# A change to a kernel

A Trainium2 kernel in Tile. Each change is traced through the code before it is run; then its result is given, and at the end why.

## The inputs

From the reference program:

~~~python
D_MODEL = 2048
BATCH = 1
SEQ = 256
DEPTH = 1
ATTN_HEADS = 8
HEAD_DIM = 128
ATTN_WIDTH = ATTN_HEADS * HEAD_DIM
CONV_WIDTH = D_MODEL // 2
CONV_K = 3
MOBA_BLOCK = 256
MOBA_TOP_K = 3
QUERY_CHUNK = 64
D_FF = 4 * D_MODEL
PLE_DIM = 256
RMS_EPS = 1e-6
IN_SIZES = (ATTN_WIDTH, ATTN_WIDTH, ATTN_WIDTH, CONV_WIDTH, CONV_WIDTH, CONV_WIDTH, D_MODEL, D_MODEL)
IN_COLS = sum(IN_SIZES)
kernel_name = 'hybrid_moba_shortconv_block'
_drawn_inputs = setup_inputs
def setup_inputs(seed: int = 0) -> dict:
    key = jax.random.key(seed)
    ks = jax.random.split(key, 16)
    f32 = jnp.float32
    def nrm(k, shape, scale):
        return jax.random.normal(k, shape, f32) * scale
    def gain(k, shape):
        return 1.0 + 0.05 * jax.random.normal(k, shape, f32)
    return {
        'x': nrm(ks[0], (BATCH, SEQ, D_MODEL), 1.0),
        'p': nrm(ks[1], (DEPTH, BATCH, SEQ, PLE_DIM), 1.0),
        'g_mix': gain(ks[2], (DEPTH, D_MODEL)),
        'w_in': nrm(ks[3], (DEPTH, D_MODEL, IN_COLS), D_MODEL ** -0.5),
        'g_q': gain(ks[4], (DEPTH, HEAD_DIM)),
        'g_k': gain(ks[5], (DEPTH, HEAD_DIM)),
        'w_conv': nrm(ks[6], (DEPTH, CONV_K, CONV_WIDTH), CONV_K ** -0.5),
        'w_attn_out': nrm(ks[7], (DEPTH, ATTN_WIDTH, D_MODEL), ATTN_WIDTH ** -0.5),
        'w_conv_out': nrm(ks[8], (DEPTH, CONV_WIDTH, D_MODEL), CONV_WIDTH ** -0.5),
        'w_o': nrm(ks[9], (DEPTH, D_MODEL, D_MODEL), D_MODEL ** -0.5),
        'g_mlp': gain(ks[10], (DEPTH, D_MODEL)),
        'w_up': nrm(ks[11], (DEPTH, D_MODEL, D_FF), D_MODEL ** -0.5),
        'w_down': nrm(ks[12], (DEPTH, D_FF, D_MODEL), D_FF ** -0.5),
        'g_ple': gain(ks[13], (DEPTH, D_MODEL)),
        'w_ple_gate': nrm(ks[14], (DEPTH, D_MODEL, D_MODEL), D_MODEL ** -0.5),
        'w_ple_proj': nrm(ks[15], (DEPTH, PLE_DIM, D_MODEL), PLE_DIM ** -0.5),
    }
def setup_inputs(seed=0):
    import zlib
    import numpy as np
    out = dict(_drawn_inputs(seed))
    spreads = {}
    factors = {'g_q': 8.0, 'g_k': 8.0, 'g_ple': 23.076}
    for name, (base, spread) in spreads.items():
        noise = np.random.default_rng([zlib.crc32(name.encode()), seed]).standard_normal(out[name].shape)
        drawn = base * np.exp(spread * noise) if base else spread * noise
        out[name] = __import__('jax').numpy.asarray(drawn.astype(out[name].dtype))
    for name, factor in factors.items():
        out[name] = (out[name] * factor).astype(out[name].dtype)
    return out
~~~

## The kernel

This version passes the check below.

~~~python
from contextlib import ExitStack
import concourse.bass as bass
import concourse.tile as tile
from concourse import mybir
from concourse.masks import make_causal_mask, make_identity
from concourse._compat import with_exitstack
F32 = mybir.dt.float32
F32R = mybir.dt.float32r
AF = mybir.ActivationFunctionType
ALU = mybir.AluOpType
AX = mybir.AxisListType
PSUM = bass.MemoryType.PSUM
N_SLOT = 45
P = 128
S = 256
D = 2048
NT = S // P
HEADS = 8
HD = 128
CW = 512
KU = 4
UNIT = 2048
HALF = UNIT // 2
EPS = 1e-6
SCALE = HD ** -0.5
MASKED = -3.0e38
G_MIX, G_MLP, G_PLE, G_Q, G_K, W_CONV = 0, 16, 32, 48, 49, 50
N_VEC = W_CONV + 24
@with_exitstack
def hybrid_block_kernel(ctx: ExitStack, tc: tile.TileContext, ins: dict, out: bass.AP):
    nc = tc.nc
    const = ctx.enter_context(tc.tile_pool(name="const", bufs=1))
    wp = ctx.enter_context(tc.tile_pool(name="wp", bufs=7))
    bp = ctx.enter_context(tc.tile_pool(name="bp", bufs=N_SLOT))
    sm = ctx.enter_context(tc.tile_pool(name="sm", bufs=2))
    pp = ctx.enter_context(tc.tile_pool(name="pp", bufs=1, space=PSUM))
    dram = ctx.enter_context(tc.tile_pool(name="dram", bufs=1, space=bass.MemoryType.DRAM))
    def slot(shape, dtype, name):
        return bp.tile(shape, dtype, tag="slot", name=name)
    banks = {"acc": [0, 1, 2, 3, 4, 5], "tr": [6, 7]}
    def psum(kind, shape, name):
        i = banks[kind].pop(0)
        banks[kind].append(i)
        return pp.tile(shape, F32, tag=f"b{i}", name=name)
    def bank(name):
        return psum("acc", [P, CW], name)
    ordered = [False]
    def inorder(ins):
        return tc.keep_in_program_order(ins) if ordered[0] else ins
    def act(*args, **kw):
        return inorder(nc.scalar.activation(*args, **kw))
    def mm(*args, **kw):
        return inorder(nc.tensor.matmul(*args, **kw))
    def load(*args):
        return inorder(nc.sync.dma_start(*args))
    class vec_ops:
        def __getattr__(self, name):
            return lambda *args, **kw: inorder(getattr(nc.vector, name)(*args, **kw))
    dve = vec_ops()
    vec = const.tile([P, N_VEC], F32, name="vec")
    nc.scalar.dma_start(vec, ins["vec"])
    half = const.tile([P, 8], F32, name="half")
    dve.memset(half, -0.5)
    warm = const.tile([P, 8], F32, name="warm")
    act(warm, half, AF.Copy)
    ident = const.tile([P, P], F32, name="ident")
    make_identity(nc, ident)
    ones = const.tile([P, P], F32, name="ones")
    nc.gpsimd.memset(ones, 1.0)
    mask = const.tile([P, 3, P], F32, name="mask")
    make_causal_mask(nc, mask[:, 0, :], MASKED)
    nc.gpsimd.memset(mask[:, 1, :], 0.0)
    make_causal_mask(nc, mask[:, 2, :], MASKED)
    def col(i):
        return vec[:, i:i + 1]
    def rsqrt_mean(dst, sumsq, n, k):
        dve.tensor_scalar(dst, sumsq, 1.0 / n, EPS, op0=ALU.mult, op1=ALU.add)
        nc.gpsimd.tensor_tensor(dst, dst, half[:, :k], op=ALU.pow)
    def high(hi, src):
        act(hi, src, AF.Copy)
    def low(lo, src, hi):
        dve.tensor_sub(lo, src, hi.bitcast(F32))
    def split(hi, lo, src, gain=None):
        if gain is None:
            act(hi, src, AF.Copy)
            dve.tensor_sub(lo, src, hi.bitcast(F32))
        else:
            act(hi, src, AF.Copy, scale=gain)
            dve.scalar_tensor_tensor(lo, src, gain, hi.bitcast(F32), op0=ALU.mult, op1=ALU.subtract)
    def xsplit(xs, k, src, gain=None, room=None):
        x = slot([P, 2, S], F32R, "x") if room is None else room
        split(x[:, 0, :], x[:, 1, :], src, gain)
        xs[k] = x
    pending = []
    def run_pending(n):
        for _ in range(min(n, len(pending))):
            pending.pop(0)()
    def split_half(raw, step=HALF, between=None):
        hi = wp.tile([P, HALF], F32R, tag="hi", name="w_hi")
        lo = wp.tile([P, HALF], F32R, tag="lo", name="w_lo")
        for i in range(0, HALF, step):
            if between:
                between(i // step)
            split(hi[:, i:i + step], lo[:, i:i + step], raw[:, i:i + step])
        return hi, lo
    def load_unit(w):
        raw = wp.tile([P, UNIT], F32, tag="raw", name="raw", bufs=4)
        load(raw, w)
        return [split_half(raw[:, h * HALF:(h + 1) * HALF]) for h in range(2)]
    def load_half(w):
        raw = wp.tile([P, HALF], F32, tag="raw", name="raw", bufs=4)
        load(raw, w)
        return split_half(raw)
    def load_rows(w):
        raw = wp.tile([P, UNIT], F32, tag="raw", name="raw", bufs=4)
        load(raw.rearrange("p (n f) -> p n f", n=4), w.rearrange("n p f -> p n f"))
        src = raw.rearrange("p (n k m) -> p k n m", n=4, k=KU)
        halves = []
        for h in range(2):
            hi = wp.tile([P, HALF], F32R, tag="hi", name="w_hi")
            lo = wp.tile([P, HALF], F32R, tag="lo", name="w_lo")
            view = [t.rearrange("p (k n m) -> p k n m", n=4, k=2) for t in (hi, lo)]
            for j in range(2):
                split(view[0][:, j], view[1][:, j], src[:, 2 * h + j])
            halves.append((hi, lo))
        return halves
    def rows(units, xs, name, pops=1):
        nu = len(units)
        ps = [bank(f"ps_{name}_{t}") for t in range(NT)]
        for u, unit in enumerate(units):
            wt = unit()
            for j in range(KU):
                k = KU * u + j
                hi, lo = (p[:, (j % 2) * CW:(j % 2 + 1) * CW] for p in wt[j // 2])
                for t in range(NT):
                    xh, xl = (xs[k][:, i, t * P:(t + 1) * P] for i in range(2))
                    mm(ps[t], xh, hi, start=k == 0, stop=False)
                    mm(ps[t], xh, lo, start=False, stop=False)
                    mm(ps[t], xl, hi, start=False, stop=k == KU * nu - 1)
            run_pending(pops)
        return ps
    def qkv(c, loader=load_unit):
        return [lambda u=u: loader(ins["w_qkv"][c, u]) for u in range(4)]
    def tiles(wname, n, us=range(4)):
        w = ins[wname]
        return [lambda u=u: load_rows(w[n:n + 4, :, u * CW:(u + 1) * CW]) for u in us]
    def tile_of(wt, part, i):
        return wt[i // 8][part][:, (i % 8) * P:(i % 8 + 1) * P]
    def cols(wt, xs, name, at=0, nk=16, flush=None, ps=None):
        ps = bank(f"ps_{name}") if ps is None else ps
        def high(k):
            mm(ps, tile_of(wt, 0, at + k), xs[k].rearrange("p a s -> p (a s)"), start=k == 0, stop=k == nk - 1)
        for k in range(nk - 1):
            if k == flush:
                run_pending(len(pending))
            high(k)
        for k in range(nk):
            mm(ps[:, S:], tile_of(wt, 1, at + k), xs[k][:, 0, :], start=False, stop=False)
        high(nk - 1)
        return ps
    def summed(wt, xs, name, at=0, nk=16):
        ps = bank(f"ps_{name}")
        for k in range(nk):
            for part, i in ((0, 0), (0, 1), (1, 0)):
                mm(ps[:, :S], tile_of(wt, part, at + k), xs[k][:, i, :], start=(k, part, i) == (0, 0, 0), stop=k == nk - 1 and part == 1)
        return ps
    def total(dst, ps):
        act(dst, ps[:, S:], AF.Copy)
        dve.tensor_add(dst, ps[:, :S], dst)
    def temp(name):
        return sm.tile([P, S], F32, tag="temp", name=name, bufs=10)
    def square_sum(ss, i, src):
        if i == 0:
            act(ss, src, AF.Square)
        else:
            sq = sm.tile([P, 2, S], F32, tag="sq", name="sq", bufs=1)
            act(sq, src, AF.Square)
            dve.tensor_add(ss, ss, sq)
    def rstd_columns(ss, name):
        ps = psum("tr", [P, NT], f"ps_ss_{name}")
        for t in range(NT):
            for i in range(2):
                mm(ps[:, t:t + 1], ss[:, i, t * P:(t + 1) * P], ones[:, 0:1], start=i == 0, stop=i == 1)
        rstd = const.tile([P, NT], F32, name=f"rstd_{name}")
        rsqrt_mean(rstd, ps, D, NT)
        return rstd
    def rstd_rows(rstd, name):
        diag = slot([P, NT, P], F32, f"diag_{name}")
        for t in range(NT):
            dve.tensor_scalar_mul(diag[:, t, :], ident, rstd[:, t:t + 1])
        ps = psum("tr", [P, S], f"ps_rstd_{name}")
        mm(ps, ones, diag.rearrange("p t s -> p (t s)"), start=True, stop=True)
        row = const.tile([P, S], F32, name=f"rstd_row_{name}")
        act(row, ps, AF.Copy)
        return row
    xT, st0, xraw = {}, {}, {}
    ss0 = slot([P, 2, S], F32, "ss0")
    def load_first(w):
        raw = wp.tile([P, UNIT], F32, tag="raw", name="raw", bufs=4)
        at = len(xraw)
        for i in range(KU):
            load(raw[:, i * CW:(i + 1) * CW], w[:, i * CW:(i + 1) * CW])
            if i % 2 == 0:
                u = at + i // 2
                xraw[u] = slot([P, 2, S], F32, f"x_{u}")
                src = ins["xT"][u].rearrange("p (k s) -> p k s", s=S)
                if u == 0:
                    for k in range(2):
                        load(xraw[u][:, k, :], src[:, k, :])
                else:
                    load(xraw[u], src)
        def split_x(k):
            xsplit(xT, k, xraw[k // 2][:, k % 2, :], col(G_MIX + k))
        return [split_half(raw[:, h * HALF:(h + 1) * HALF], CW, lambda i: split_x(2 * (at + h) + i)) for h in range(2)]
    def x_stats():
        for u in range(8):
            pending.append(lambda u=u: square_sum(ss0, u, xraw[u]))
        pending.append(lambda: st0.update(col=rstd_columns(ss0, "mix")))
        pending.append(lambda: st0.update(row=rstd_rows(st0["col"], "mix")))
    qs, ks, vs = {}, {}, {}
    def tokens(ps, name):
        parts = []
        for t in range(NT):
            raw = slot([P, CW], F32, f"{name}_{t}")
            act(raw, ps[t], AF.Copy, scale=st0["col"][:, t:t + 1])
            parts.append(raw)
        return parts
    def qk_evac(ps, name):
        parts = tokens(ps, name)
        ssq = sm.tile([P, NT, 4], F32, tag="ssqh", name=f"ssq_{name}")
        for t in range(NT):
            junk = sm.tile([P, HD], F32, tag="junk", name="junk", bufs=1)
            for h in range(4):
                act(junk, parts[t][:, h * HD:(h + 1) * HD], AF.Square, accum_out=ssq[:, t, h:h + 1])
        rinv = sm.tile([P, NT, 4, 1], F32, tag="rinvh", name=f"rinv_{name}")
        rsqrt_mean(rinv.rearrange("p t h o -> p (t h o)"), ssq.rearrange("p t h -> p (t h)"), HD, NT * 4)
        for t in range(NT):
            heads = parts[t].rearrange("p (h d) -> p h d", d=HD)
            dve.tensor_mul(heads, heads, rinv[:, t].to_broadcast([P, 4, HD]))
        return parts
    attnT = {}
    def head(h):
        c, o = h // 4, (h % 4) * HD
        st = {}
        def qk_transpose():
            ps = psum("tr", [P, 2, S], f"tr_qk_{h}")
            for i, src in enumerate((qs[c], ks[c])):
                for t in range(NT):
                    nc.tensor.transpose(ps[:, i, t * P:(t + 1) * P], src[t][:, o:o + HD], ident)
            qk = slot([P, 2, S], F32, f"qkT_{h}")
            for i, g in enumerate((G_Q, G_K)):
                act(qk[:, i, :], ps[:, i, :], AF.Copy, scale=col(g))
            st["qk"] = qk
        def scores():
            qk = st["qk"]
            ps = psum("tr", [P, 3, P], f"ps_s_{h}")
            mm(ps[:, 0, :], qk[:, 0, :P], qk[:, 1, :P], start=True, stop=True)
            mm(ps[:, 1:3, :], qk[:, 0, P:], qk[:, 1, :], start=True, stop=True)
            s = slot([P, 3, P], F32, f"s_{h}")
            dve.scalar_tensor_tensor(s, ps, SCALE, mask, op0=ALU.mult, op1=ALU.add)
            nmax = sm.tile([P, NT], F32, tag="nmax", name=f"nmax_{h}")
            den = sm.tile([P, NT], F32, tag="den", name=f"den_{h}")
            for t, part in enumerate((s[:, 0, :], s[:, 1:3, :].rearrange("p a b -> p (a b)"))):
                dve.tensor_reduce(nmax[:, t:t + 1], part, axis=AX.X, op=ALU.max, negate=True)
                act(part, part, AF.Exp, bias=nmax[:, t:t + 1], accum_out=den[:, t:t + 1])
            dve.reciprocal(den, den)
            dve.tensor_scalar_mul(s[:, 0, :], s[:, 0, :], den[:, 0:1])
            dve.tensor_scalar_mul(s[:, 1:3, :], s[:, 1:3, :], den[:, 1:2])
            st["p"] = s
        def p_transpose():
            ps = psum("tr", [P, 3, P], f"tr_p_{h}")
            for i in range(3):
                nc.tensor.transpose(ps[:, i, :], st["p"][:, i, :], ident)
            pT = slot([P, 3, P], F32, f"pT_{h}")
            act(pT, ps, AF.Copy)
            st["pT"] = pT
        def values():
            pT = st["pT"]
            ps = psum("tr", [P, S], f"ps_o_{h}")
            mm(ps, vs[c][0][:, o:o + HD], pT[:, 0:2, :], start=True, stop=False)
            mm(ps[:, P:], vs[c][1][:, o:o + HD], pT[:, 2, :], start=False, stop=True)
            xsplit(attnT, h, ps)
        pending.extend((qk_transpose, scores, p_transpose, values))
    for c in range(2):
        if c == 0:
            ps_q = rows(qkv(0, load_first), xT, "q0")
            x_stats()
            ps_k = rows(qkv(2), xT, "k0", pops=3)
            qs[c], ks[c] = qk_evac(ps_q, "q0"), qk_evac(ps_k, "k0")
        else:
            qs[c] = qk_evac(rows(qkv(1), xT, "q1"), "q1")
            ks[c] = qk_evac(rows(qkv(3), xT, "k1"), "k1")
        vs[c] = tokens(rows(qkv(4 + c), xT, f"v{c}"), f"v{c}")
        for h in range(4 * c, 4 * c + 4):
            head(h)
    w_in = ins["w_in"]
    row0 = st0["row"]
    convT = {}
    for j in range(8):
        cc, cx, cb = temp("cc"), temp("cx"), temp("cb")
        for i, dst in ((1, cc), (2, cx), (0, cb)):
            total(dst, cols(load_unit(w_in[8 * i + j]), xT, f"conv{i}_{j}"))
            dve.tensor_mul(dst, dst, row0)
            run_pending(1)
        u = sm.tile([P, S + 2], F32, tag="u", name=f"u_{j}")
        nc.gpsimd.memset(u[:, 0:2], 0.0)
        dve.tensor_mul(u[:, 2:], cc, cx)
        y = temp("y")
        act(y, u[:, 2:], AF.Copy, scale=col(W_CONV + 16 + j))
        dve.scalar_tensor_tensor(y, u[:, 1:S + 1], col(W_CONV + 8 + j), y, op0=ALU.mult, op1=ALU.add)
        dve.scalar_tensor_tensor(y, u[:, 0:S], col(W_CONV + j), y, op0=ALU.mult, op1=ALU.add)
        dve.tensor_mul(y, y, cb)
        xsplit(convT, j, y)
    def transposed(n, src, done):
        ps = psum("tr", [P, 2, S], f"tr_{n}")
        for i in range(2):
            o = (n + i) % 4 * P
            for t in range(NT):
                nc.tensor.transpose(ps[:, i, t * P:(t + 1) * P], src[t][:, o:o + P], ident)
        done(n, ps)
    mT = {}
    def split_m(n, ps):
        room = wp.tile([P, 2, 2, S], F32R, tag="t", name="x_m", bufs=2) if n < 4 else None
        for i in range(2):
            xsplit(mT, n + i, ps[:, i, :], room=None if room is None else room[:, i])
    for c in range(4):
        gates = []
        for i in range(2):
            ps = rows(tiles("w_in", 24 + 16 * i + 4 * c), xT, f"g{i}_{c}", pops=2)
            g = [slot([P, CW], F32, f"g{i}_{c}_{t}") for t in range(NT)]
            for t in range(NT):
                act(g[t], ps[t], AF.Sigmoid, scale=st0["col"][:, t:t + 1])
            gates.append(g)
        run_pending(len(pending))
        for i, xs in enumerate((attnT, convT)):
            ps = rows(tiles("w_branch", 4 * c, range(2 * i, 2 * i + 2)), xs, f"y{i}_{c}")
            for t in range(NT):
                dve.tensor_mul(gates[i][t], ps[t], gates[i][t])
        for t in range(NT):
            dve.tensor_add(gates[0][t], gates[0][t], gates[1][t])
        for n in (4 * c, 4 * c + 2):
            pending.append(lambda n=n, m=gates[0]: transposed(n, m, split_m))
    r = {}
    def add_to_r(n, src):
        dst = r[n // 2][:, n % 2, :]
        for i in range(2):
            dve.tensor_add(dst, src[:, i * S:(i + 1) * S], dst)
    for u in range(8):
        r[u] = slot([P, 2, S], F32, f"r_{u}")
        load(r[u], ins["xT"][u].rearrange("p (k s) -> p k s", s=S))
    hT = {}
    ss1 = slot([P, 2, S], F32, "ss1")
    r_kept = [dram.tile([P, 2, S], F32, tag=f"r{u}", name=f"r_kept_{u}") for u in range(8)]
    for n in range(16):
        add_to_r(n, cols(load_unit(ins["w_o"][n]), mT, f"o_{n}", flush=12))
        xsplit(hT, n, r[n // 2][:, n % 2, :], col(G_MLP + n))
        if n % 2 == 1:
            square_sum(ss1, n // 2, r[n // 2])
            nc.gpsimd.dma_start(r_kept[n // 2], r[n // 2])
    LEAD = 6
    hP = {}
    row1 = None
    ss2 = slot([P, 2, S], F32, "ss2")
    uT, u_raw, wS, sums, wU, evac = {}, {}, {}, {}, {}, {}
    banks["acc"], banks["tr"] = [4, 5, 6], [2, 3]
    prod = {}
    units = []
    for q in range(4):
        units += [("up", i) for i in range(16 * q + (q > 0), 16 * q + 16 + (q < 3))]
        units += [("dn", (q, n)) for n in range(8, 16)]
    up_at = {i: g for g, (kind, i) in enumerate(units) if kind == "up"}
    NU = len(units)
    units += [("pg", (n, n + 1)) for n in range(0, LEAD, 2)]
    gates = {}
    todo = [(j, x) for j in range(32) for x in range(4)]
    staged = []
    for g in range(NU + 1):
        kind = units[min(g, NU - 1)][0]
        quota = 2 if kind == "dn" or g >= 76 and g % 2 == 0 else 1
        some = []
        while todo and len(some) < quota and up_at[2 * todo[0][0] + 1] + 3 <= g:
            some.append(todo.pop(0))
        staged.append(some)
    assert not todo
    def stages(g):
        return staged[g] if 0 <= g < len(staged) else ()
    def load_halves(raw, gates, h):
        for i, n in enumerate(gates):
            load(raw[:, i * HALF:(i + 1) * HALF], ins["w_ple_gate"][n][:, h * HALF:(h + 1) * HALF])
    def gate_part(n, wt, ks, first):
        ps = gates[n]
        def high_part(k):
            mm(ps, wt[0][:, k % 8 * P:(k % 8 + 1) * P], hP[k].rearrange("p a s -> p (a s)"), start=first and k == ks[0], stop=not first and k == ks[-1])
        for k in ks if first else ks[:-1]:
            high_part(k)
        for k in ks:
            mm(ps[:, S:], wt[1][:, k % 8 * P:(k % 8 + 1) * P], hP[k][:, 0, :], start=False, stop=False)
        if not first:
            high_part(ks[-1])
    def load_raw(g):
        if g < len(units):
            kind, i = units[g]
            wU[g] = [wp.tile([P, UNIT], F32, tag="raw", name="raw", bufs=4)]
            if kind == "pg":
                load_halves(wU[g][0], i, 1)
            else:
                load(wU[g][0], ins["w_up"][i] if kind == "up" else ins["w_down"][16 * i[0] + i[1]])
    def half_tiles(name):
        return tuple(wp.tile([P, HALF], F32R, tag=t, name=f"{name}_{t}") for t in ("hi", "lo"))
    def unit_half(g, h):
        if g >= len(units):
            return (lambda: None,) * 2
        raw = wU[g][0][:, h * HALF:(h + 1) * HALF]
        hi, lo = half_tiles("w")
        wU[g].append((hi, lo))
        return lambda: high(hi, raw), lambda: low(lo, raw, hi)
    def load_pair(j):
        q, k = j // 8, 2 * (j % 8)
        raw = wp.tile([P, 4, CW], F32, tag="raw", name="raw_s", bufs=4)
        for i, (n, d) in enumerate(((0, 0), (4, 1), (4, 0), (0, 1))):
            src = ins["w_down"][16 * q + n:16 * q + n + 4, :, (k + d) * P:(k + d + 1) * P]
            load(raw[:, i, :].rearrange("p (n m) -> p n m", n=4), src.rearrange("n p m -> p n m"))
        wS[j] = {"raw": raw}
    def sum_u(j):
        a11, a12, a21, a22 = (u_raw[2 * j + k][:, t * P:(t + 1) * P] for t in range(2) for k in range(2))
        s = slot([P, 4, P], F32, "s_raw")
        dve.tensor_add(s[:, 0, :], a21, a22)
        dve.tensor_sub(s[:, 1, :], s[:, 0, :], a11)
        dve.tensor_sub(s[:, 2, :], a11, a21)
        dve.tensor_sub(s[:, 3, :], a12, s[:, 1, :])
        sums[j] = s
    def keep(w, names, hi, lo):
        for i, name in enumerate(names):
            w[name] = hi[:, i * CW:(i + 1) * CW], lo[:, i * CW:(i + 1) * CW]
    def stage(j, x):
        w = wS[j]
        flat = "p a f -> p (a f)"
        if x == 0:
            if j not in sums:
                sum_u(j)
            hi, lo = half_tiles("b")
            keep(w, ("B11", "B22"), hi, lo)
            s = sums.pop(j)
            sh, sl = (slot([P, 4, P], F32R, f"s_{i}") for i in range(2))
            for i in range(4):
                w[f"S{i + 1}"] = sh[:, i, :], sl[:, i, :]
            return [], [(hi, lo, w["raw"][:, 0:2, :].rearrange(flat)), (sh, sl, s)]
        if x == 1:
            raw = w["raw"]
            t = w["t13"] = wp.tile([P, 2, CW], F32, tag="t", name="t13", bufs=2)
            hi, lo = half_tiles("t13")
            keep(w, ("T1", "T3"), hi, lo)
            return [lambda: dve.tensor_sub(t, raw[:, 0:2, :], raw[:, 2:3, :].to_broadcast([P, 2, CW]))], [(hi, lo, t.rearrange(flat))]
        if x == 2:
            raw, t13 = w["raw"], w["t13"]
            t = w["t24"] = wp.tile([P, 2, CW], F32, tag="t", name="t24", bufs=2)
            hi, lo = (slot([P, CW], F32R, f"b21_{n}") for n in range(2))
            w["B21"] = hi, lo
            return [
                lambda: dve.tensor_add(t[:, 0, :], raw[:, 1, :], t13[:, 0, :]),
                lambda: dve.tensor_sub(t[:, 1, :], t[:, 0, :], raw[:, 3, :]),
            ], [(hi, lo, raw[:, 3, :])]
        hi, lo = half_tiles("t24")
        keep(w, ("T2", "T4"), hi, lo)
        more = [lambda: sum_u(j + 1)] if j + 1 < 32 and 2 * j + 3 in u_raw else []
        return more, [(hi, lo, w["t24"].rearrange(flat))]
    def make_stages(some):
        made = [(x, *stage(j, x)) for j, x in some]
        for _, do, _ in made:
            for work in do:
                work()
        splits = [t for x in (0, 2, 3, 1) for y, _, ts in made if y == x for t in ts]
        for hi, _, src in splits:
            high(hi, src)
        for hi, lo, src in splits:
            low(lo, src, hi)
    PRODUCTS = ((("P1", "A11", "B11", 0, 3), ("P3", "S4", "B22", 0, 3)),
                (("P5", "S1", "T1", 0, 3), ("P7", "S3", "T3", 0, 2)),
                (("P7", "S3", "T3", 2, 3), ("P2", "A12", "B21", 0, 3)),
                (("P6", "S2", "T2", 0, 3), ("P4", "A22", "T4", 0, 3)))
    def products(j, x):
        for name, a, b, n0, n1 in PRODUCTS[x]:
            if j == 0 and n0 == 0:
                prod[name] = pp.tile([P, CW], F32, tag=f"b{int(name[1]) - 1}", name=name)
            if a[0] == "A":
                at = slice((int(a[1]) - 1) * P, int(a[1]) * P)
                xs = [uT[2 * j + int(a[2]) - 1][:, h, at] for h in range(2)]
            else:
                xs = wS[j][a]
            for n in range(n0, n1):
                mm(prod[name], xs[n == 2], wS[j][b][n == 1], start=(j, n) == (0, 0), stop=(j, n) == (31, 2))
    def evacuated(ps, name):
        st = slot([P, CW], F32, name)
        act(st, ps, AF.Copy)
        return st
    def up_sum(k, st):
        a = u_raw[k] = temp("a")
        dve.tensor_add(a, st[:, :S], st[:, S:])
        dve.scalar_tensor_tensor(a, a, 0.0, row1, op0=ALU.max, op1=ALU.mult)
    def up_high(k):
        act(u_raw[k], u_raw[k], AF.Square)
        uT[k] = slot([P, 2, S], F32R, "x")
        high(uT[k][:, 0, :], u_raw[k])
    def up_low(k):
        low(uT[k][:, 1, :], u_raw[k], uT[k][:, 0, :])
    def enter_ple(u):
        square_sum(ss2, len(hP), r[u])
        for i in range(2):
            xsplit(hP, 2 * u + i, r[u][:, i, :], col(G_PLE + 2 * u + i))
    def dn_done(q, n, st):
        if q < 3 or n < 14:
            for i in range(2):
                nc.gpsimd.dma_start(r_kept[n // 2][:, n % 2, :], st[:, i * S:(i + 1) * S], accum_op=ALU.add)
        else:
            add_to_r(n, st)
    def end_r(n, ps):
        u = n // 2
        dve.tensor_add(r[u], ps, r[u])
        enter_ple(u)
    def end_products():
        p1 = evacuated(prod["P1"], "p1")
        u2, c11, u3, c12, c21, c22 = (slot([P, CW], F32, n) for n in ("u2", "c11", "u3", "c12", "c21", "c22"))
        dve.tensor_add(u2, prod["P6"], p1)
        dve.tensor_add(c11, prod["P2"], p1)
        dve.tensor_add(u3, prod["P7"], u2)
        dve.tensor_sub(c21, u3, prod["P4"])
        dve.tensor_sub(c12, u2, prod["P5"])
        dve.tensor_sub(c22, u3, prod["P5"])
        dve.tensor_add(c12, c12, prod["P3"])
        banks["acc"], banks["tr"] = [7, 1, 5], [0, 6]
        for n, m in ((0, (c11, c21)), (2, (c11, c21)), (4, (c12, c22)), (6, (c12, c22))):
            pending.append(lambda n=n, m=m: transposed(n, m, end_r))
    def load_r(u):
        r[u] = slot([P, 2, S], F32, f"r_{u}")
        nc.gpsimd.dma_start(r[u], r_kept[u])
    for g in range(2):
        load_raw(g)
        for h in range(2):
            for work in unit_half(g, h):
                work()
    load_raw(2)
    ended = False
    for g in range(len(units)):
        kind, i = units[g]
        ordered[0] = g > 1
        if g == 5:
            banks["acc"] = [7]
        load_raw(g + 3)
        for j, x in stages(g + 2):
            if x == 0:
                load_pair(j)
        if g == 85:
            for u in (0, 1, 2, 3, 7):
                load_r(u)
        if g in (92, 94, 95):
            load_r({92: 4, 94: 5, 95: 6}[g])
        if kind == "pg":
            banks["acc"] = [[7, 5], [1, 3], [4, 2]][i[0] // 2]
        else:
            xs = hT if kind == "up" else {k: uT[16 * i[0] + k] for k in range(16)}
            ps = cols(wU[g][1:], xs, f"{kind}_{g}")
        if g == 0:
            rstd1 = rstd_columns(ss1, "mlp")
        if g == 1:
            row1 = rstd_rows(rstd1, "mlp")
        done = [n for n in range(g) if n in evac] if g > 1 else []
        ups = [units[n][1] for n in done if units[n][0] == "up"]
        on_act, on_dve = unit_half(g + 2, 0)
        on_act()
        for n in done:
            if units[n][0] == "up":
                up_sum(units[n][1], evac.pop(n))
        on_dve()
        for k in ups:
            up_high(k)
        for k in ups:
            up_low(k)
        for n in done:
            if units[n][0] == "dn":
                dn_done(*units[n][1], evac.pop(n))
        for u in {94: (4,), 95: (5,), 96: (7, 6)}.get(g, ()):
            enter_ple(u)
        if kind == "pg":
            for n, wt in zip(i, wU[g][1:]):
                gates[n] = bank(f"ps_pg_{n}")
                gate_part(n, wt, range(8, 16), True)
                if n > 0:
                    run_pending(1)
        make_stages(stages(g))
        for work in unit_half(g + 2, 1):
            work()
        if kind != "pg":
            evac[g] = evacuated(ps, kind)
        if kind == "up" and i == 63:
            up_sum(i, evac.pop(g))
            up_high(i)
            up_low(i)
        for j, x in stages(g - 1):
            products(j, x)
        if not ended and prod and not any(staged[g:]):
            ended = True
            end_products()
    ordered[0] = False
    banks["acc"] = [7, 5, 1, 3, 4, 2]
    praw = slot([P, 2, S], F32, "p")
    load(praw, ins["pT"].rearrange("p (k s) -> p k s", s=S))
    pT = {}
    for k in range(2):
        xsplit(pT, k, praw[:, k, :])
    def finish(n, gate, proj):
        y = temp(f"o_{n}")
        if n < 15:
            total(y, gate)
            dve.tensor_mul(y, y, row2)
        else:
            dve.tensor_mul(y, gate[:, :S], row2)
        act(y, y, AF.Sigmoid)
        if n < 15:
            z = temp(f"proj_{n}")
            if n < 4:
                dve.tensor_add(z, proj[:, :S], proj[:, S:])
            else:
                total(z, proj)
        else:
            z = proj[:, :S]
        dve.tensor_mul(y, z, y)
        dve.tensor_add(y, y, r[n // 2][:, n % 2, :])
        load(out[n * P:(n + 1) * P, :], y)
    ready, projs = [], {}
    for n in range(16):
        if n == 0:
            wproj = load_half(ins["w_ple_proj"][0])
            for m in range(4):
                projs[m] = evacuated(cols([wproj], pT, f"proj_{m}", at=2 * m, nk=2, ps=psum("tr", [P, CW], f"ps_proj_{m}")), "proj")
        elif n % 4 == 0:
            wproj = load_half(ins["w_ple_proj"][n // 4])
        if n < LEAD:
            if n % 2 == 0:
                raw = wp.tile([P, UNIT], F32, tag="raw", name="raw", bufs=4)
                load_halves(raw, (n, n + 1), 0)
            gate = gates[n]
            gate_part(n, split_half(raw[:, n % 2 * HALF:(n % 2 + 1) * HALF]), range(8), False)
        else:
            gate = (cols if n < 15 else summed)(load_unit(ins["w_ple_gate"][n]), hP, f"pg_{n}")
        if n < 4:
            proj = projs[n]
        else:
            proj = (cols if n < 15 else summed)([wproj], pT, f"proj_{n}", at=2 * (n % 4), nk=2)
        ready.append((n, gate, proj))
        if n == 0:
            rstd2 = rstd_columns(ss2, "ple")
            continue
        if n == 1:
            row2 = rstd_rows(rstd2, "ple")
        for args in ready:
            finish(*args)
        ready = []
def _chunks(w):
    import numpy as _np
    k, n = w.shape
    w = w.reshape(k // (KU * P), KU, P, n // CW, CW).transpose(3, 0, 2, 1, 4)
    return _np.ascontiguousarray(w).reshape(n // CW, k // (KU * P), P, UNIT)
def _tiles(w):
    import numpy as _np
    k, n = w.shape
    w = w.reshape(k // D, 16, P, n // P, P).transpose(0, 3, 2, 1, 4)
    return _np.ascontiguousarray(w).reshape(-1, P, UNIT)
def kernel(**inputs):
    import numpy as _np
    import concourse.bacc as _bacc
    from concourse.bass_utils import run_bass_kernel_spmd as _run
    a = {k: _np.asarray(v) for k, v in inputs.items()}
    def pairs(v):
        t = v.T.reshape(-1, 2, P, S).transpose(0, 2, 1, 3)
        return _np.ascontiguousarray(t).reshape(-1, P, 2 * S)
    lay = {"xT": pairs(a["x"][0]), "pT": pairs(a["p"][0, 0])[0]}
    rows = [a[k][0].reshape(-1, P) for k in ("g_mix", "g_mlp", "g_ple", "g_q", "g_k", "w_conv")]
    lay["vec"] = _np.ascontiguousarray(_np.concatenate(rows, axis=0).T)
    w_in = a["w_in"][0]
    lay["w_qkv"] = _chunks(w_in[:, :3 * HEADS * HD])
    lay["w_in"] = _tiles(w_in[:, 3 * HEADS * HD:])
    lay["w_branch"] = _tiles(_np.concatenate([a["w_attn_out"][0], a["w_conv_out"][0]], axis=0))
    for k in ("w_o", "w_up", "w_down", "w_ple_gate"):
        lay[k] = _tiles(a[k][0])
    w = a["w_ple_proj"][0].reshape(2, P, 4, 4, P).transpose(2, 1, 3, 0, 4)
    lay["w_ple_proj"] = _np.ascontiguousarray(w).reshape(4, P, HALF)
    nc = _bacc.Bacc("TRN2", target_bir_lowering=False, num_devices=1)
    ins = {
        k: nc.dram_tensor(f"in_{k}_dram", v.shape, mybir.dt.from_np(v.dtype), kind="ExternalInput").ap()
        for k, v in lay.items()
    }
    out = nc.dram_tensor("out_dram", (D, S), F32, kind="ExternalOutput").ap()
    with tile.TileContext(nc) as tc:
        hybrid_block_kernel(tc, ins, out)
    r = _run(nc, [{f"in_{k}_dram": v for k, v in lay.items()}], core_ids=[0])
    return _np.ascontiguousarray(r.results[0]["out_dram"].T).reshape(1, S, D)
~~~

## The check

Each version is built for the chip and then run in the instruction-level simulator with its race detector on. The run must end, and the outputs must be finite and agree with the reference within bounds. A version can fail by a data race, a semaphore race, a deadlock, NaN or inf, wrong values, a read of memory that it has not written, or a refusal by the build. The simulator fills memory that was never written with NaN and refuses most reads of bytes that still belong to an earlier tile. Tile gives a tile its slot at its first write; tiles of one tag take their slots in the order in which the code first writes them, while other ready work may be reordered; a deadlock over slots is found when the kernel is built.

## Change 1, to the kernel above

~~~diff
--- before.py
+++ after.py
@@ -6,6 +6,7 @@
 from concourse._compat import with_exitstack
 F32 = mybir.dt.float32
 F32R = mybir.dt.float32r
+BF16 = mybir.dt.bfloat16
 AF = mybir.ActivationFunctionType
 ALU = mybir.AluOpType
 AX = mybir.AxisListType
@@ -59,6 +60,11 @@
     dve = vec_ops()
     vec = const.tile([P, N_VEC], F32, name="vec")
     nc.scalar.dma_start(vec, ins["vec"])
+    zero = const.tile([P, CW], BF16, name="zero")
+    dve.memset(zero, 0.0)
+    idle = psum("tr", [P, CW], "idle")
+    for _ in range(9):
+        mm(idle, zero[:, :P], zero, start=True, stop=True)
     half = const.tile([P, 8], F32, name="half")
     dve.memset(half, -0.5)
     warm = const.tile([P, 8], F32, name="warm")
@@ -195,28 +201,68 @@
         return row
     xT, st0, xraw = {}, {}, {}
     ss0 = slot([P, 2, S], F32, "ss0")
-    def load_first(w):
-        raw = wp.tile([P, UNIT], F32, tag="raw", name="raw", bufs=4)
-        at = len(xraw)
-        for i in range(KU):
-            load(raw[:, i * CW:(i + 1) * CW], w[:, i * CW:(i + 1) * CW])
-            if i % 2 == 0:
-                u = at + i // 2
-                xraw[u] = slot([P, 2, S], F32, f"x_{u}")
-                src = ins["xT"][u].rearrange("p (k s) -> p k s", s=S)
-                if u == 0:
-                    for k in range(2):
-                        load(xraw[u][:, k, :], src[:, k, :])
-                else:
-                    load(xraw[u], src)
-        def split_x(k):
-            xsplit(xT, k, xraw[k // 2][:, k % 2, :], col(G_MIX + k))
-        return [split_half(raw[:, h * HALF:(h + 1) * HALF], CW, lambda i: split_x(2 * (at + h) + i)) for h in range(2)]
-    def x_stats():
-        for u in range(8):
-            pending.append(lambda u=u: square_sum(ss0, u, xraw[u]))
-        pending.append(lambda: st0.update(col=rstd_columns(ss0, "mix")))
+    def load_x(u, k=None):
+        if u not in xraw:
+            xraw[u] = slot([P, 2, S], F32, f"x_{u}")
+        src = ins["xT"][u].rearrange("p (k s) -> p k s", s=S)
+        if k is None:
+            load(xraw[u], src)
+        else:
+            load(xraw[u][:, k, :], src[:, k, :])
+    def first_chunks(chunks, names):
+        ps = [[bank(f"ps_{name}_{t}") for t in range(NT)] for name in names]
+        wt, raw = {}, {}
+        ordered[0] = True
+        def load_w(k, c):
+            raw[k, c] = slot([P, CW], F32, "raw_first")
+            load(raw[k, c], ins["w_qkv"][chunks[c], k // KU][:, k % KU * CW:(k % KU + 1) * CW])
+        def product(c, k):
+            hi, lo = (p[:, k % 2 * CW:(k % 2 + 1) * CW] for p in wt[c, k // 2])
+            for i, w in ((0, hi), (0, lo), (1, hi)):
+                for t in range(NT):
+                    mm(ps[c][t], xT[k][:, i, t * P:(t + 1) * P], w, start=k == 0 and (i, w) == (0, hi), stop=k == 15 and i == 1)
+        def parts(c, k):
+            if k % 2 == 0:
+                wt[c, k // 2] = tuple(wp.tile([P, HALF], F32R, tag=n, name=f"w_{n}") for n in ("hi", "lo"))
+            return [p[:, k % 2 * CW:(k % 2 + 1) * CW] for p in wt[c, k // 2]]
+        for k in range(16):
+            if k == 0:
+                load_w(0, 0)
+                load_x(0, 0)
+                load_w(0, 1)
+                load_w(0, 2)
+                load_x(0, 1)
+            else:
+                for c in range(3):
+                    load_w(k, c)
+                if k % 2 == 1 and k < 15:
+                    load_x(k // 2 + 1)
+        for k in range(16):
+            src, gain = xraw[k // 2][:, k % 2, :], col(G_MIX + k)
+            x = xT[k] = slot([P, 2, S], F32R, "x")
+            w = [parts(c, k) for c in range(3)]
+            if k < 4:
+                high(w[0][0], raw[k, 0])
+                dve.tensor_scalar(x[:, 0, :], src, gain, None, op0=ALU.mult)
+                low(w[0][1], raw[k, 0], w[0][0])
+                dve.scalar_tensor_tensor(x[:, 1, :], src, gain, x[:, 0, :].bitcast(F32), op0=ALU.mult, op1=ALU.subtract)
+            else:
+                split(x[:, 0, :], x[:, 1, :], src, gain)
+            for c in range(k < 4, 3):
+                split(w[c][0], w[c][1], raw[k, c])
+            if k % 2 == 1:
+                square_sum(ss0, k // 2, xraw[k // 2])
+            if k < 12:
+                for c in range(3):
+                    product(c, k)
+        for c in range(3):
+            for k in range(12, 16):
+                product(c, k)
+            if c == 0:
+                st0["col"] = rstd_columns(ss0, "mix")
+        ordered[0] = False
         pending.append(lambda: st0.update(row=rstd_rows(st0["col"], "mix")))
+        return ps
     qs, ks, vs = {}, {}, {}
     def tokens(ps, name):
         parts = []
@@ -283,14 +329,13 @@
         pending.extend((qk_transpose, scores, p_transpose, values))
     for c in range(2):
         if c == 0:
-            ps_q = rows(qkv(0, load_first), xT, "q0")
-            x_stats()
-            ps_k = rows(qkv(2), xT, "k0", pops=3)
+            ps_q, ps_k, ps_v = first_chunks((0, 2, 4), ("q0", "k0", "v0"))
             qs[c], ks[c] = qk_evac(ps_q, "q0"), qk_evac(ps_k, "k0")
+            vs[c] = tokens(ps_v, "v0")
         else:
             qs[c] = qk_evac(rows(qkv(1), xT, "q1"), "q1")
             ks[c] = qk_evac(rows(qkv(3), xT, "k1"), "k1")
-        vs[c] = tokens(rows(qkv(4 + c), xT, f"v{c}"), f"v{c}")
+            vs[c] = tokens(rows(qkv(5), xT, "v1"), "v1")
         for h in range(4 * c, 4 * c + 4):
             head(h)
     w_in = ins["w_in"]
~~~

### Trace

1. The diff, hunk by hunk.
 - `BF16` alias.
 - After the `vec` load: const tile `zero` [128,512] bf16, DVE memset, PSUM tile `idle` from `psum("tr", ...)` (bank 6, tag `b6`), nine matmuls.
 - `load_first` and `x_stats` go; `load_x` and `first_chunks` come. These touch tag `slot` of `bp` (raw weights `raw_first`, `x_{u}`, `xT` tiles, `ss0`), tags `hi` and `lo` of `wp`, banks 0 to 5, and `ordered[0]`, set True inside and False at the end. `rstd_columns` is called directly instead of through `pending`.
 - The caller takes three PSUM pairs and evacuates `vs[0]` there; for c = 1, `rows(qkv(5))`.

2. The warm-up matmuls. `zero` is written whole by `dve.memset(zero, 0.0)` before `mm(idle, zero[:, :P], zero, ...)` reads it; Tile orders DVE before TensorE. The output is [128,512] fp32 = 2048 bytes, exactly one bank, and bf16 operands with an fp32 output match the Trainium skill's PSUM page on TensorE outputs. Nothing reads `idle`. After `banks["tr"]` rotates to [7, 6], the next tile of bank 6 waits for the release of `idle`. No junk reaches a result. This closes.

3. PSUM for the three chunks. `bank` pops 0,1 for q0, 2,3 for k0, 4,5 for v0. `rstd_columns` in the tail uses `tr`, bank 7, so no two open groups share a bank. `start` is true for `k == 0 and (i, w) == (0, hi)`, once per bank t; at (0, lo) the comparison is between views of different tiles. `stop` falls at k = 15, i = 1, the last of the three parts for that c. The flags hold.

4. The new operands. `dve.tensor_scalar(x[:, 0, :], src, gain, None, op0=ALU.mult)` takes SBUF input and a [P,1] pointer scalar; output is float32r, as `low` already writes. `gain` comes from `vec`, loaded by the scalar queue, so it has a writer. Legal on what is printed.

5. Tags `hi` and `lo`, 7 buffers each. `parts(c, k)` makes a new tile at even k, three per pair of k. In the tail k = 12 to 15 keep 2 × 3 = 6 tiles live, below 7. Pair k = 14 needs tiles whose readers are `product(c, 8..11)`, all issued earlier. No cycle lies here.

6. Tag `slot`, 45 buffers (`N_SLOT = 45`). How many tiles are first written by the first loop alone? Trip k = 0: `load_w(0,0)`, `load_x(0,0)`, `load_w(0,1)`, `load_w(0,2)`, `load_x(0,1)`: 3 raw tiles and `x_0`, 4 slots. Trip k = 1: 3 raw and `x_1`, 8 total. Trip k = 2: 3, 11 total. Odd k below 15 add one x tile, so each pair of trips adds 7. After k = 11: 4 + 3·11 + 6 = 43. At k = 12, `load_w(12,0)` and `load_w(12,1)` take 44 and 45; `load_w(12,2)` asks for a 46th. The last trip, k = 15, adds 3 raw and no x. The total is 48 + 8 = 56 tiles, eleven above 45.

7. Are there earlier tiles in the tag that make this better or worse? `ss0` is created before, but its first write is `square_sum(ss0, 0, ...)` at k = 1 of the second loop, so it holds no slot yet. The 45 are thus all available to the loads, which is the most favourable case.

8. Can the 46th load get its slot by a release? The earliest candidates are the `raw_first` tiles of k = 0. `raw[0,0]` is read by `high(w[0][0], raw[k, 0])` on ScalarE, then by `low(w[0][1], raw[k, 0], w[0][0])` on DVE. In the code, between these, stands `dve.tensor_scalar(x[:, 0, :], src, gain, None, op0=ALU.mult)`, also on DVE. Since `ordered[0] = True`, each of them passes through `tc.keep_in_program_order`, so `low` does not precede the `tensor_scalar`.

9. What does that `tensor_scalar` wait for? It is the first write of `xT[0]`, `slot([P, 2, S], F32R, "x")`, tag `slot`. First writes of one tag go in the order of the code: `xT[0]` is number 57, after all 56 loads. So it waits for loads 46 to 56 to get slots first. Even were that order absent, with 45 loads holding the slots there is none left for it.

10. Could another tile be released instead? `raw[0,1]` and `raw[0,2]` need `split` in `for c in range(k < 4, 3)`, that is c = 1, 2; its `dve.tensor_sub` is on DVE behind the same `tensor_scalar`. `raw[1,*]` and later are behind it too. `x_0` is read by the two DVE writes of `xT[0]` and `xT[1]` and by `square_sum` at k = 1, all later. ScalarE's `high` can run for the three k = 0 tiles, but a tile is freed only when every accessor is done, and each has a DVE reader. No release among the 45 exists.

11. So the cycle: load 46 (`raw[12,2]`) waits for a release of a raw tile; that release waits for a DVE `low` or `sub`; that waits, by program order on DVE, for the `tensor_scalar` into `xT[0]`; that waits for a slot behind load 46 to 56. It does not depend on DMA timing. A different interleaving might have escaped it had the loads stood next to their splits in the code, but the two `for k in range(16)` loops are separate.

12. Remaining places. `rstd_columns(ss0, "mix")` reads `ss0` after all eight `square_sum` calls. `pending` then holds only the `row` step, popped by the first `run_pending` in `rows(qkv(1))`, ahead of `row0 = st0["row"]`. `st0["col"]` is set before `tokens`. `qkv(5)` for c = 1 equals the old 4 + c. These hold.

13. Weighing: values, banks and dependencies all look consistent, but the slot demand of the first loop, 56 against 45, with the first consumer's own slot behind it and DVE held in order, gives a closed wait on every schedule. Such a deadlock over slots is expected when the kernel is built, before any number is computed. Forecast: deadlock.

Verdict before the run: it deadlocks (chance of passing: 7 in 100).

### Result

The version deadlocked.

~~~text
DeadlockException: Deadlock detected!
Tile u_2_1861 (needed by I-1862, InstMemset from kernel.py::351) is waiting for a slot of tag 'u' of pool 'sm' (bufs=2); all of that tag's slots are held by u_0_1511, u_1_1683.
Tile raw_first_205 (needed by I-206, InstDMACopy from kernel.py::56) is waiting for a slot of tag 'slot' of pool 'bp' (bufs=45); all of that tag's slots are held by raw_first_114, raw_first_118, raw_first_120, raw_first_123, raw_first_125, raw_first_127, raw_first_131, raw_first_133, raw_first_135, raw_first_137, raw_first_139, raw_first_141, raw_first_145, raw_first_147, raw_first_149, raw_first_151, raw_first_153, raw_first_155, raw_first_159, raw_first_161, raw_first_163, raw_first_165, raw_first_167, raw_first_169, raw_first_173, raw_first_175, raw_first_177, raw_first_179, raw_first_181,  [cut]
Tile raw_976 (needed by I-977, InstDMACopy from kernel.py::56) is waiting for a slot of tag 'raw' (without tag= or offset=, a tile's tag is its name) of pool 'wp' (bufs=4); all of that tag's slots are held by raw_783, raw_824, raw_866, raw_914.
If the tiles on a line above must be live at the same time, raise bufs= for their tag or give some of them another tag.
  line 738, in kernel: with tile.TileContext(nc) as tc:
~~~

## Trying a fix

Steps 6 to 11 found it: `raw_first_205`, on the line for tag 'slot' (bufs=45, holder list cut), is likely step 6's 46th tile. The 'u' and 'raw' lines likely follow from it. A repair must put consumers between the loads; the loop boundary is that place.

~~~diff
--- before.py
+++ after.py
@@ -226,5 +226,5 @@
                 wt[c, k // 2] = tuple(wp.tile([P, HALF], F32R, tag=n, name=f"w_{n}") for n in ("hi", "lo"))
             return [p[:, k % 2 * CW:(k % 2 + 1) * CW] for p in wt[c, k // 2]]
-        for k in range(16):
+        def load_trip(k):
             if k == 0:
                 load_w(0, 0)
@@ -238,5 +238,9 @@
                 if k % 2 == 1 and k < 15:
                     load_x(k // 2 + 1)
+        for k in range(8):
+            load_trip(k)
         for k in range(16):
+            if k < 8:
+                load_trip(k + 8)
             src, gain = xraw[k // 2][:, k % 2, :], col(G_MIX + k)
             x = xT[k] = slot([P, 2, S], F32R, "x")
~~~

Eight trips of loads take 24 raw and 5 x slots, 29. Each later trip adds its loads and one `xT` tile and releases three raw tiles, plus an x tile when odd. With `ss0`, the peak is 41 of 45, in trip 7, and every release depends only on earlier code. The `hi` and `lo` tags keep at most six live tiles. The remaining risk is a hidden second fault, such as SBUF space tightened by `zero`. Chance of passing: 86 in 100.

The patched version passed the check.

The pass bears out the slot count and clears the forecast's worry over a second fault, though not on a chip. The patch cures the fault: the same loads feed the same splits and products. It gives up loading all 16 trips ahead, which 45 slots could not hold; a lead shorter than eight trips also fits the count. The printed holder names also place the waiting tile: from trip 2 on, each pair of trips begins at 131, 145, 159 and 173, fourteen apart. Carried on, trip 12 begins at `raw_first_201`, so `raw_first_205` is its third weight, the 46th tile of step 6. Consumers between the loads are not the only possible repair, as the text before the patch has it: the message also names a larger `bufs` or another tag, and neither was tried here.

## Why change 1 failed

The deciding rule stands with the check: tiles of one tag are first written in code order, so a load cannot get a slot whose release needs a first write of the same tag that stands later in the code. Before the change, `load_first` was called once per unit and its splits followed, so each unit loaded two x tiles ahead of its own four `xT` tiles, and the weights came through tag `raw`, outside `slot`.

On a chip. The build stops while the instructions are being ordered, so no program exists and nothing reaches a chip.

The trace in hindsight. The forecast was right, for the real cause. Step 6 decided it with its count, and steps 8 to 10 made it certain with the DVE order and the place of `xT[0]`; these hold. The verdict rested on no left-out line.

The patched version keeps the warm-up matmuls, bank use, flags and `hi`/`lo` counts of steps 2 to 5 and the places of step 12, so its pass agrees with those closures in the simulator. Step 11's remark that loads beside their splits might escape is what the patch does, eight trips ahead.

To carry over. When a change moves loads into a loop of their own ahead of their consumers, count the first writes in the shared tag up to the first consumer's own output tile, and compare with `bufs`. A count above `bufs` is a deadlock when every release that could free a slot must come after a later first write of that tag, whether through its data or through an engine held in program order.
